# A change to a kernel

A Trainium2 kernel in Tile for eight cores. Each change is traced through the code before it is run; then its result is given, and at the end why.

## The inputs

From the reference program:

~~~python
D_MODEL = 1024
BATCH = 1
SEQ = 1024
DEPTH = 1
N_META = 16
Q_BLOCK = 128
N_DIFF_HEADS = 4
DIFF_QK_DIM = 64
DIFF_V_DIM = 2 * DIFF_QK_DIM
DIFF_WIDTH = N_DIFF_HEADS * DIFF_V_DIM
N_SB_HEADS = 8
SB_HEAD_DIM = 64
SB_WIDTH = N_SB_HEADS * SB_HEAD_DIM
MIX_WIDTH = DIFF_WIDTH + SB_WIDTH
PROJ_SIZES = (
    N_DIFF_HEADS * 2 * DIFF_QK_DIM,
    N_DIFF_HEADS * 2 * DIFF_QK_DIM,
    N_DIFF_HEADS * DIFF_V_DIM,
    N_SB_HEADS * SB_HEAD_DIM,
    N_SB_HEADS * SB_HEAD_DIM,
    N_SB_HEADS * SB_HEAD_DIM,
)
PROJ_WIDTH = sum(PROJ_SIZES)
D_FF = 2816
CONV_WIDTH = 3
EPS = 1e-6
kernel_name = "hymba_diffattn_stickbreaking_convffn"
_drawn_inputs = setup_float32
def setup_float32(seed: int = 0) -> dict:
    key = jax.random.key(0)
    ks = jax.random.split(key, 16)
    f32 = jnp.float32
    nrm = lambda k, shape, s: jax.random.normal(k, shape, f32) * s
    return {
        "x": nrm(ks[0], (BATCH, SEQ, D_MODEL), 1.0),
        "meta_tokens": nrm(ks[1], (N_META, D_MODEL), 1.0),
        "g_attn": 1.0 + nrm(ks[2], (DEPTH, D_MODEL), 0.02),
        "w_in": nrm(ks[3], (DEPTH, D_MODEL, PROJ_WIDTH), D_MODEL ** -0.5),
        "lam_q1": nrm(ks[4], (DEPTH, DIFF_QK_DIM), 0.1),
        "lam_k1": nrm(ks[5], (DEPTH, DIFF_QK_DIM), 0.1),
        "lam_q2": nrm(ks[6], (DEPTH, DIFF_QK_DIM), 0.1),
        "lam_k2": nrm(ks[7], (DEPTH, DIFF_QK_DIM), 0.1),
        "g_diff": 1.0 + nrm(ks[8], (DEPTH, DIFF_V_DIM), 0.02),
        "g_sb": 1.0 + nrm(ks[9], (DEPTH, SB_HEAD_DIM), 0.02),
        "w_out": nrm(ks[10], (DEPTH, MIX_WIDTH, D_MODEL), MIX_WIDTH ** -0.5),
        "g_ffn": 1.0 + nrm(ks[11], (DEPTH, D_MODEL), 0.02),
        "w_up": nrm(ks[12], (DEPTH, D_MODEL, 2 * D_FF), D_MODEL ** -0.5),
        "conv_w": nrm(ks[13], (DEPTH, CONV_WIDTH, 2 * D_FF), CONV_WIDTH ** -0.5),
        "conv_b": nrm(ks[14], (DEPTH, 2 * D_FF), 0.01),
        "w_down": nrm(ks[15], (DEPTH, D_FF, D_MODEL), D_FF ** -0.5),
        "g_final": 1.0 + nrm(jax.random.fold_in(key, 99), (D_MODEL,), 0.02),
    }
def setup_float32(seed=0):
    import zlib
    import numpy as np
    out = dict(_drawn_inputs(seed))
    spreads = {}
    factors = {'lam_k1': 3.76,
     'lam_q2': 3.955,
     'g_diff': 5.873,
     'g_sb': 4.522,
     'g_ffn': 4.637,
     'conv_b': 8.0,
     'g_final': 2.858}
    for name, (base, spread) in spreads.items():
        noise = np.random.default_rng([zlib.crc32(name.encode()), seed]).standard_normal(out[name].shape)
        drawn = base * np.exp(spread * noise) if base else spread * noise
        out[name] = __import__('jax').numpy.asarray(drawn.astype(out[name].dtype))
    for name, factor in factors.items():
        out[name] = (out[name] * factor).astype(out[name].dtype)
    return out
def setup_inputs():
    return {k: jnp.asarray(v).astype(jnp.bfloat16) for k, v in setup_float32(0).items()}
~~~

## The kernel

This version passes the check below.

~~~python
import math
import numpy as np
import ml_dtypes
from concourse import mybir
import concourse.bass as bass
BF = mybir.dt.bfloat16
F32 = mybir.dt.float32
ALU = mybir.AluOpType
ACT = mybir.ActivationFunctionType
AX = mybir.AxisListType
ENG = mybir.EngineType
P = 128
L = 1040
LP = 1152
NM = 16
D = 1024
KC = D // P
DFF = 2816
NJ = DFF // P
NT = 9
EPS = 1e-6
LAM_INIT = 0.8 - 0.6 * math.exp(-0.3 * 0)
NEG = -1e30
TH = 64
T = TH + 2
CW = 512
CLO = (NM, NM + CW)
NP_ = NJ // 2
def input_shard_spec():
    return {}
def _tables():
    bf = ml_dtypes.bfloat16
    r = np.arange(P)
    mask_s = np.where(r[None, :] > r[:, None], NEG, 0.0)
    mask_t = np.where(r[:, None] > r[None, :], NEG, 0.0)
    mask_ts = np.where(r[:, None] >= r[None, :], NEG, 0.0)
    nincl = np.where(r[:, None] >= r[None, :], -1.0, 0.0)
    w = np.zeros((P, 256))
    w[:, 128] = 1.0
    w[:, 160] = 1.0
    b64 = np.kron(np.eye(2), np.ones((64, 64))) / 64.0
    b128 = np.ones((P, P)) / 128.0
    b1024 = np.ones((P, P)) / 1024.0
    parts = (("mask_ts", mask_ts), ("mask_s", mask_s), ("mask_t", mask_t), ("nincl", nincl), ("w", w),
             ("b64", b64), ("b128", b128), ("b1024", b1024))
    const = np.concatenate([a for _, a in parts], axis=1)
    offs = {}
    o = 0
    for name, a in parts:
        offs[name] = (o, a.shape[1])
        o += a.shape[1]
    t = np.arange(L)
    hi, lo = (t // 8) * 8, t % 8
    alq = np.zeros((8, 4, L))
    alk = np.zeros((8, 4, L))
    sel = np.zeros((8, P, T + 2))
    for c in range(8):
        s = 4.0 ** -(c // 2 + 1)
        alq[c, 0] = 1
        alq[c, 1] = 1
        alq[c, 2] = -s * hi
        alq[c, 3] = -s * lo
        alk[c, 0] = s * hi
        alk[c, 1] = s * lo
        alk[c, 2] = 1
        alk[c, 3] = 1
        for j in range(TH):
            sel[c, j, 2 + j] = 1.0
        for j in range(2):
            sel[c, TH + j, j] = 1.0 if c == 0 else 0.0
            sel[c, TH + 2 + j, j] = 0.0 if c == 0 else 1.0
        sel[c, :, T] = (r // 64 == c % 2)
    ksel = np.zeros((64, LP))
    blk = np.arange(LP) // P
    for rr in range(9):
        ksel[rr] = np.where(rr > blk, -1.0, 0.0)
        ksel[32 + rr] = ksel[rr]
    return ksel.astype(bf), np.eye(P).astype(bf), const.astype(bf), offs, alq.astype(bf), alk.astype(bf), sel.astype(bf)
def kernel(tc, ins, outs):
    nc = tc.nc
    out = outs[0]
    V, S, G, TE, SP = nc.vector, nc.scalar, nc.gpsimd, nc.tensor, nc.sync
    ksel, idt, const, offs, alq, alk, selt = _tables()
    ksel_d = nc.inline_tensor(ksel, name="k_ksel")
    id_d = nc.inline_tensor(idt, name="k_id")
    const_d = nc.inline_tensor(const, name="k_const")
    alq_d = nc.inline_tensor(alq, name="k_alq")
    alk_d = nc.inline_tensor(alk, name="k_alk")
    sel_d = nc.inline_tensor(selt, name="k_sel")
    x = ins["x"].rearrange("o s d -> (o s) d")
    meta = ins["meta_tokens"]
    w_in = ins["w_in"].rearrange("o k n -> (o k) n").rearrange("(c p) n -> p c n", p=P)
    w_up = ins["w_up"].rearrange("o k n -> (o k) n").rearrange("(c p) n -> p c n", p=P)
    w_out = ins["w_out"].rearrange("o k n -> (o k) n").rearrange("(c p) n -> p c n", p=P)
    w_dn = ins["w_down"].rearrange("o k n -> (o k) n").rearrange("(c p) n -> p c n", p=P)
    cp = tc.alloc_tile_pool(name="const", bufs=1)
    mp = tc.alloc_tile_pool(name="main", bufs=1)
    pp = tc.alloc_tile_pool(name="psum", bufs=1, space=bass.MemoryType.PSUM)
    def wtile():
        return pp.tile([P, 512], F32, name="w", tag="w", bufs=5)
    def acctile():
        return pp.tile([P, 512], F32, name="acc", tag="acc", bufs=3)
    ctx = tc.manual_schedule()
    ctx.__enter__()
    idb = cp.tile([P, P], BF, name="idb")
    ident = idb[:]
    cst = cp.tile([P, const.shape[1]], BF, name="cst")
    def C(name):
        o, n = offs[name]
        return cst[:, o:o + n]
    w_off = offs["w"][0]
    ga = cp.tile([8, P], BF, name="ga")
    wv = mp.tile([P, KC, 192], BF, name="wv", tag="wv")
    wqk = mp.tile([P, KC, 256], BF, name="wqk", tag="wqk")
    row = lambda ap: ap.rearrange("o (c p) -> (o c) p", p=P)
    warm = mp.tile([P, 512], BF, name="warm", tag="spA")
    V.memset(warm[:], 0.0)
    apid = nc.scalar.partition_id()
    gpid = nc.gpsimd.partition_id()
    S.dma_start(ga[:], row(ins["g_attn"]))
    S.dma_start(wv[:, :, 64:192], w_in[:, :, bass.ds((apid >> 1) * 128 + 1024, 128)])
    S.dma_start(wv[:, :, 0:64], w_in[:, :, bass.ds(apid * 64 + 2560, 64)])
    S.preload_act_table(ACT.Softplus)
    G.dma_start(wqk[:, :, 0:64], w_in[:, :, bass.ds(gpid * 64, 64)])
    G.dma_start(wqk[:, :, 64:128], w_in[:, :, bass.ds(gpid * 64 + 1536, 64)])
    xa = mp.tile([P, 4, D], BF, name="xa", tag="xa")
    xb = mp.tile([P, 4, D], BF, name="xb", tag="xb")
    x8 = mp.tile([P, D], BF, name="x8", tag="x8")
    xt = [xa[:, i, :] for i in range(4)] + [xb[:, i, :] for i in range(4)] + [x8[:]]
    for i in range(NT):
        if i == 0:
            SP.dma_start(xt[i][0:NM, :], meta[:, :])
            SP.dma_start(xt[i][NM:P, :], x[0:P - NM, :])
        else:
            n = P if i < 8 else NM
            SP.dma_start(xt[i][:n, :], x[P * i - NM:P * i - NM + n, :])
        if i == 0:
            SP.dma_start(idb[:], id_d[:, :])
        if i == 3:
            spid = nc.sync.partition_id()
            SP.dma_start(wqk[:, :, 128:192], w_in[:, :, bass.ds(spid * 64 + 512, 64)])
            SP.dma_start(wqk[:, :, 192:256], w_in[:, :, bass.ds(spid * 64 + 2048, 64)])
    pw = pp.tile([P, 512], F32, name="w", tag="w", bufs=5)
    for i in range(12):
        TE.matmul(pw[:], lhsT=warm[:, 0:P], rhs=warm[:], start=True, stop=True)
    qk4 = mp.tile([P, 4, LP], BF, name="qk4", tag="qk4")
    q_aug, k_aug, q_s, k_st = (qk4[:, i, :] for i in range(4))
    V.memset(q_aug[64:128, :], 0.0)
    V.memset(k_aug[64:128, :], 0.0)
    V.memset(k_aug[96:97, :], 1.0)
    V.memset(q_s[0:64, :], 0.0)
    V.memset(k_aug[0:64, L:], 0.0)
    V.memset(k_st[64:128, L:], 0.0)
    epsc = cp.tile([P, 1], F32, name="epsc")
    V.memset(epsc[:], EPS)
    nhalf = cp.tile([P, 1], F32, name="nhalf")
    V.memset(nhalf[:], -0.5)
    ones = cp.tile([P, P], BF, name="ones")
    V.memset(ones[:], 1.0)
    vec = cp.tile([P, 256], BF, name="vec")
    V.memset(vec[:], 0.0)
    sel = cp.tile([P, T + 2], BF, name="sel")
    emask = cp.tile([P, 1], F32, name="emask")
    lamt = cp.tile([P, 4, 64], BF, name="lamt")
    xo = [cp.tile([P, D], BF, name="xoA"), cp.tile([P, D], BF, name="xoB")]
    SP.dma_start(q_aug[64:68, :L], alq_d[bass.ds(spid, 1), :, :].rearrange("o r l -> (o r) l"))
    SP.dma_start(k_aug[64:68, :L], alk_d[bass.ds(spid, 1), :, :].rearrange("o r l -> (o r) l"))
    SP.dma_start(k_st[0:64, :], ksel_d[:, :])
    SP.dma_start(cst[:], const_d[:, :])
    wo_t = mp.tile([P, KC, D], BF, name="wo_t", tag="wo")
    cw = ins["conv_w"].rearrange("o k n -> (o k) n")
    smalls = [(sel[:], sel_d[bass.ds(spid, 1), :, :].rearrange("o r l -> (o r) l")),
              (vec[8:16, 0:P], row(ins["g_ffn"])),
              (vec[16:17, 0:P], ins["g_diff"][:, :]),
              (vec[17:18, 0:64], ins["g_sb"][:, :]),
              (vec[17:18, 64:128], ins["g_sb"][:, :]),
              (vec[18:62, 0:P], row(ins["conv_b"])),
              (vec[62:106, 0:P], row(cw[0:1, :])),
              (vec[0:44, P:256], row(cw[1:2, :])),
              (vec[44:88, P:256], row(cw[2:3, :])),
              (vec[88:96, P:256], ins["g_final"].rearrange("(c p) -> c p", p=P))]
    for i, nm in enumerate(("lam_q1", "lam_q2", "lam_k1", "lam_k2")):
        smalls.append((lamt[:, i, :], ins[nm][0:1, :].broadcast_to([P, 64])))
    smalls += [(xo[0][0:TH, :], x[bass.ds(spid * TH, TH), :]),
               (xo[0][TH:TH + 2, :], meta[NM - 2:NM, :]),
               (xo[0][TH + 2:TH + 4, :], x[bass.ds(((spid + 15) % 16) * TH + TH - 2, 2), :]),
               (xo[1][0:T, :], x[bass.ds(spid * TH + (CW - 2), T), :])]
    for c in range(0, KC, 2):
        SP.dma_start(wo_t[:, c:c + 2, :], w_out[:, c:c + 2, :])
        for dst, src in smalls[:4]:
            SP.dma_start(dst, src)
        smalls = smalls[4:]
    for dst, src in smalls:
        SP.dma_start(dst, src)
    wu_t = {}
    wd_t = {}
    def load_up(g, view):
        wu_t[g] = view
        for h in range(2):
            for c in range(0, KC, 4):
                SP.dma_start(view[:, c:c + 4, h, :], w_up[:, c:c + 4, h * DFF + g * 256:h * DFF + (g + 1) * 256])
    def load_dn(g, view):
        vs = view if isinstance(view, list) else [view[:, 0, :], view[:, 1, :]]
        wd_t[g] = vs
        for j in range(2):
            SP.dma_start(vs[j], w_dn[:, g * 2 + j, :])
    def up_tile(tag):
        return mp.tile([P, KC, 2, 256], BF, name="wu", tag=tag)[:]
    def dn_tile(tag):
        return mp.tile([P, 2, D], BF, name="wd", tag=tag)[:]
    NE = 6
    for g in range(NE):
        load_up(g, up_tile(f"wu{g}"))
        load_dn(g, dn_tile(f"wd{g}"))
    pg = wtile()
    TE.matmul(pg[:, 0:8], lhsT=ga[:], rhs=idb[0:8, 0:8], start=True, stop=True)
    g_attn = cp.tile([P, 8], F32, name="g_attn")
    V.tensor_copy(g_attn[:], pg[:, 0:8])
    def wv_scale():
        for c in range(KC):
            V.tensor_scalar(wv[:, c, :], wv[:, c, :], g_attn[:, c:c + 1], None, op0=ALU.mult)
    xnT = mp.tile([P, KC, L], BF, name="xnT", tag="xnT")
    vall = mp.tile([P, NT, 258], BF, name="vall", tag="vall")
    V.memset(vall[:, 8, 0:256], 0.0)
    V.memset(vall[:, :, 256:257], 1.0)
    mtok = lambda i: P if i < 8 else NM
    rss = {}
    def norm_t(i):
        n = mtok(i)
        ss = mp.tile([P, 1], F32, name="ss", tag="ss", bufs=9)
        junk = mp.tile([P, D], BF, name="junk", tag="junk", bufs=1)
        S.activation(junk[:n, :], xt[i][:n, :], ACT.Square, accum_out=ss[:n, :])
        rs = mp.tile([P, 1], F32, name="rs", tag="rs", bufs=9)
        ms = mp.tile([P, 1], F32, name="ms", tag="ms", bufs=9)
        G.tensor_scalar(ms[:n, :], ss[:n, :], 1.0 / D, EPS, op0=ALU.mult, op1=ALU.add)
        G.tensor_tensor(rs[:n, :], ms[:n, :], nhalf[:n, 0:1], op=ALU.pow)
        rss[i] = rs
    dgs = {}
    def diag(i):
        n = mtok(i)
        dg = mp.tile([P, P], BF, name="dg", tag="dg", bufs=5)
        V.tensor_scalar(dg[:n, :n], idb[:n, :n], rss[i][:n, :], None, op0=ALU.mult)
        dgs[i] = dg
    def trans(i):
        n = mtok(i)
        dg = dgs[i]
        for h in range(2):
            pt = wtile()
            ptv = pt[:].rearrange("p (c t) -> p c t", c=4)
            for c in range(4):
                cc = h * 4 + c
                TE.matmul(ptv[:, c, :n], lhsT=xt[i][:n, cc * P:(cc + 1) * P], rhs=dg[:n, :n], start=True, stop=True)
            if h == 1 and i % 2 == 1:
                S.activation(xnT[:, h * 4:h * 4 + 4, i * P:i * P + n], ptv[:, :, :n], ACT.Copy)
            else:
                V.tensor_copy(xnT[:, h * 4:h * 4 + 4, i * P:i * P + n], ptv[:, :, :n])
    def vproj(i):
        n = mtok(i)
        pv = wtile()
        for c in range(KC):
            TE.matmul(pv[:n, :192], lhsT=xnT[:, c, i * P:i * P + n], rhs=wv[:, c, :], start=c == 0, stop=c == KC - 1)
        S.activation(vall[:n, i, 64:256], pv[:n, :192], ACT.Copy)
        G.tensor_copy(vall[:n, i, 0:64], vall[:n, i, 64:128])
    def qk_group(lo, hi):
        n = hi - lo
        pq = acctile()
        for c in range(KC):
            TE.matmul(pq[:, :n], lhsT=wqk[:, c, 0:128], rhs=xnT[:, c, lo:hi], start=(c == 0), stop=(c == KC - 1))
        V.tensor_scalar(q_s[64:128, lo:hi], pq[64:128, :n], 0.125, None, op0=ALU.mult)
        V.tensor_scalar(q_aug[0:64, lo:hi], pq[0:64, :n], 0.125, None, op0=ALU.mult)
        pk = acctile()
        for c in range(KC):
            TE.matmul(pk[:, :n], lhsT=wqk[:, c, 128:256], rhs=xnT[:, c, lo:hi], start=(c == 0), stop=(c == KC - 1))
        S.activation(k_st[64:128, lo:hi], pk[64:128, :n], ACT.Copy)
        S.activation(k_aug[0:64, lo:hi], pk[0:64, :n], ACT.Copy)
    def blocks(ch):
        lo = CLO[ch]
        res = []
        for b in range(5 if ch == 0 else 9):
            q0 = max(lo, b * P)
            c0 = q0 - lo
            n = CW - c0
            diag = b * P + P > lo
            m0 = q0 - b * P
            dn = min(P - m0, n) if diag else 0
            res.append((b, c0, n, m0, dn))
        return res
    spA = mp.tile([P, 1408], BF, name="spA", tag="spA")
    spB = mp.tile([P, 3456], BF, name="spB", tag="spB")
    sp_ap = {}
    def z_mm(pz, ch, b, c0, n, m0, dn, stop):
        q0 = CLO[ch] + c0
        TE.matmul(pz[:, :n], lhsT=k_st[:, b * P:(b + 1) * P], rhs=q_s[:, q0:q0 + n], start=True, stop=stop and not dn)
        if dn:
            TE.matmul(pz[:, :dn], lhsT=ident, rhs=C("mask_ts")[:, m0:m0 + dn], start=False, stop=stop)
    def z_ext(pz, stop):
        TE.matmul(pz[:, 16:18], lhsT=k_st[:, 0:P], rhs=q_s[:, 14:16], start=True, stop=False)
        TE.matmul(pz[:, 16:18], lhsT=ident, rhs=C("mask_ts")[:, 14:16], start=False, stop=stop)
    zoff = [0, 0]
    def z_units(ch):
        def unit(b, c0, n, m0, dn):
            buf = (spA, spB)[ch]
            o = zoff[ch]
            pz = wtile()
            z_mm(pz, ch, b, c0, n, m0, dn, True)
            nn = n
            if ch == 0 and b == 4:
                z_ext(pz, True)
                nn = n + 2
            S.activation(buf[:, o:o + nn], pz[:, :nn], ACT.Softplus)
            sp_ap[ch, b] = buf[:, o:o + nn]
            zoff[ch] += nn
        return [lambda a=a: unit(*a) for a in blocks(ch)]
    NMX = {0: 5, 1: 4}
    mpart = [mp.tile([P, 5, 3], F32, name=f"mpart{i}") for i in range(2)]
    negm = [mp.tile([P, 5], BF, name=f"negm{i}") for i in range(2)]
    for ch in range(2):
        V.memset(mpart[ch][:], -3e38)
        V.memset(negm[ch][:], 0.0)
    def max_units(ch):
        def unit(i, q0, qn, kend, pi, k0):
            kn = min(512, kend - k0)
            ps = wtile()
            m0 = max(k0, kend - qn)
            has = m0 < k0 + kn
            TE.matmul(ps[:qn, :kn], lhsT=q_aug[:, q0:q0 + qn], rhs=k_aug[:, k0:k0 + kn], start=True, stop=not has)
            if has:
                TE.matmul(ps[:qn, m0 - k0:kn], lhsT=ident[:, :qn], rhs=C("mask_s")[:, m0 - kend + qn:k0 + kn - kend + qn],
                          start=False, stop=True)
            V.reduce_max(mpart[ch][:qn, i, pi:pi + 1], ps[:qn, :kn], axis=AX.X)
        us = []
        for i in range(NMX[ch]):
            q0 = CLO[ch] + i * P if i < 4 else 0
            qn = P if i < 4 else NM
            kend = q0 + qn
            for pi, k0 in enumerate(range(0, kend, 512)):
                us.append(lambda a=(i, q0, qn, kend, pi, k0): unit(*a))
        us.append(lambda: V.tensor_reduce(negm[ch][:, 0:NMX[ch]], mpart[ch][:, 0:NMX[ch], :], axis=AX.X, op=ALU.max, negate=True))
        return us
    def run(us):
        for u in us:
            u()
    def weave(*lists):
        items = []
        for li, us in enumerate(lists):
            for k, u in enumerate(us):
                items.append(((k + 0.5) / len(us), li, u))
        for _, _, u in sorted(items, key=lambda t: t[:2]):
            u()
    def max_put(ch):
        lo = CLO[ch]
        pm = wtile()
        for i in range(4):
            TE.matmul(pm[:, i * P:(i + 1) * P], lhsT=negm[ch][:, i:i + 1].broadcast_to([P, P]), rhs=ident, start=True, stop=True)
        V.tensor_copy(q_aug[96:97, lo:lo + CW], pm[96:97, :])
        if ch == 0:
            pe = wtile()
            TE.matmul(pe[:, 0:NM], lhsT=negm[ch][:, 4:5].broadcast_to([P, P]), rhs=idb[:, 0:NM], start=True, stop=True)
            V.tensor_copy(q_aug[96:97, 0:NM], pe[96:97, 0:NM])
    def h_pass(ch):
        pc = acctile()
        bl = blocks(ch)
        for b, c0, n, m0, dn in bl:
            TE.matmul(pc[:, c0:], lhsT=cst[:, w_off + 128 - b:w_off + 256 - b], rhs=sp_ap[ch, b][:, :n],
                      start=b == bl[0][0], stop=b == bl[-1][0])
        hq = q_s[0:64, CLO[ch]:CLO[ch] + CW]
        V.tensor_copy(hq, pc[0:64, :])
        V.tensor_tensor(hq[32:64, :], pc[32:64, :], hq[32:64, :], op=ALU.subtract)
    slotA = cp.tile([P, 8, 2, T], BF, name="slotA")
    recvA = cp.tile([P, 8, 2, T], BF, name="recvA")
    slotB = [cp.tile([P, 8, T], BF, name=f"slotB{i}") for i in range(2)]
    recvB = [cp.tile([P, 8, T], BF, name=f"recvB{i}") for i in range(2)]
    slot = [[slotA[:, :, 0, :], slotA[:, :, 1, :]], [t[:] for t in slotB]]
    recv = [[recvA[:, :, 0, :], recvA[:, :, 1, :]], [t[:] for t in recvB]]
    def to_slot(ch, ty, writer):
        sl = slot[ch][ty]
        writer(sl[:, :, 2:T], lambda a: a[:, 0:CW].rearrange("p (s t) -> p s t", s=8))
        put_halo(ch, ty)
    def put_halo(ch, ty):
        sl = slot[ch][ty]
        V.tensor_copy(sl[:, 1:8, 0:2], sl[:, 0:7, TH:T])
        if ch == 1:
            V.tensor_copy(sl[:, 0, 0:2], slot[0][ty][:, 7, TH:T])
    LAGA = 2
    def sb_pass(ch):
        bl = blocks(ch)
        po = acctile()
        pbs = {}
        def score(k):
            b, c0, n, m0, dn = bl[k]
            last = b == bl[-1][0]
            ps = wtile()
            z_mm(ps, ch, b, c0, n, m0, dn, False)
            TE.matmul(ps[:, :n], lhsT=C("nincl"), rhs=sp_ap[ch, b][:, :n], start=False, stop=True)
            nn = n
            if ch == 0 and last:
                z_ext(ps, False)
                TE.matmul(ps[:, 16:18], lhsT=C("nincl"), rhs=sp_ap[ch, b][:, 16:18], start=False, stop=True)
                nn = n + 2
            pb = mp.tile([P, 528], BF, name="pb", tag="pb", bufs=4)
            S.activation(pb[:, :nn], ps[:, :nn], ACT.Exp)
            pbs[k] = pb
        def val(k):
            b, c0, n, m0, dn = bl[k]
            sv = lambda bb: vall[:, bb, 0:128]
            TE.matmul(po[:, c0:], lhsT=sv(b), rhs=pbs[k][:, :n], start=k == 0, stop=k == len(bl) - 1)
            if ch == 0 and k == len(bl) - 1:
                pe = wtile()
                TE.matmul(pe[:, 0:2], lhsT=sv(0), rhs=pbs[k][:, 16:18], start=True, stop=True)
                V.tensor_scalar(slot[0][1][:, 0, 0:2], pe[:, 0:2], emask[:, 0:1], None, op0=ALU.mult)
        for k in range(len(bl) + LAGA):
            if k < len(bl):
                score(k)
            if k >= LAGA:
                val(k - LAGA)
        to_slot(ch, 1, lambda o, v: V.tensor_scalar(o, v(po), emask[:, 0:1], None, op0=ALU.mult))
    def diff_pass(ch, hooks={}, tail=None):
        bl = blocks(ch)
        lo = CLO[ch]
        pa = [acctile()[:, 0:258].rearrange("p (j d) -> p j d", j=2) for _ in range(2)]
        pbs = {}
        ext = {}
        def score(k):
            b, c0, n, m0, dn = bl[k]
            ps = wtile()
            TE.matmul(ps[:, :n], lhsT=k_aug[:, b * P:(b + 1) * P], rhs=q_aug[:, lo + c0:lo + CW], start=True, stop=not dn)
            if dn:
                TE.matmul(ps[:, :dn], lhsT=ident, rhs=C("mask_t")[:, m0:m0 + dn], start=False, stop=True)
            nn = n
            if ch == 0 and k == len(bl) - 1:
                TE.matmul(ps[:, 16:18], lhsT=k_aug[:, 0:P], rhs=q_aug[:, 14:16], start=True, stop=False)
                TE.matmul(ps[:, 16:18], lhsT=ident, rhs=C("mask_t")[:, 14:16], start=False, stop=True)
                nn = n + 2
            pb = mp.tile([P, 528], BF, name="pb", tag="pb", bufs=4)
            if c0:
                G.memset(pb[:, 0:16], 0.0)
            S.activation(pb[:, 16:16 + nn], ps[:, :nn], ACT.Exp)
            pbs[k] = pb
        def val(k):
            b, c0, n, m0, dn = bl[k]
            last = k == len(bl) - 1
            for j in range(c0 // P, 4):
                o = 16 + j * P - c0
                p0 = 0 if o >= 16 else 96
                TE.matmul(pa[j // 2][p0:P, j % 2, :], lhsT=pbs[k][:, o + p0:o + P], rhs=vall[:, b, 128:257],
                          start=k == 0 and j % 2 == 0, stop=False)
            for h in range(2):
                if k == len(bl) - 3 + 2 * h:
                    TE.matmul(pa[h][:, 0, 0:1], lhsT=cst[:, w_off:w_off + P], rhs=ones[:, 0:1], start=False, stop=True)
            if ch == 0 and last:
                pe = wtile()
                TE.matmul(pe[:, 0:2], lhsT=ones[:], rhs=pbs[k][:, 32:34], start=True, stop=True)
                TE.matmul(pe[:, 2:4], lhsT=vall[:, 0, 128:256], rhs=pbs[k][:, 32:34], start=True, stop=True)
                ext["pe"] = pe
        for k in range(len(bl) + LAGA):
            if k < len(bl):
                score(k)
            if k >= LAGA:
                val(k - LAGA)
            if k in hooks:
                hooks[k]()
        rl = mp.tile([P, 6], F32, name="rl", tag="rl", bufs=1)
        on = mp.tile([P, 4, P], BF, name="on", tag="on", bufs=1)
        if ch == 0:
            V.reciprocal(rl[:, 4:6], ext["pe"][:, 0:2])
            V.tensor_tensor(slot[0][0][:, 0, 0:2], ext["pe"][:, 2:4], rl[:, 4:6], op=ALU.mult)
        pt = [wtile(), wtile()]
        for h in range(2):
            V.reciprocal(rl[:, 2 * h:2 * h + 2], pa[h][:, :, 128])
            for j in range(2):
                if h == 0:
                    S.activation(on[:, j, :], pa[0][:, j, 0:P], ACT.Copy, scale=rl[:, j:j + 1])
                else:
                    V.tensor_scalar(on[:, 2 + j, :], pa[1][:, j, 0:P], rl[:, 2 + j:3 + j], None, op0=ALU.mult)
            for j in range(2):
                TE.matmul(pt[h][:, j * P:(j + 1) * P], lhsT=on[:, 2 * h + j, :], rhs=ident, start=True, stop=True)
        sl = slot[ch][0]
        for h in range(2):
            o, v = sl[:, 4 * h:4 * h + 4, 2:T], pt[h][:, 0:256].rearrange("p (s t) -> p s t", s=4)
            if h == 0:
                S.activation(o, v, ACT.Copy)
            else:
                V.tensor_copy(o, v)
        if ch == 1:
            S.preload_act_table(ACT.Silu)
        put_halo(ch, 0)
    def wqk_scale():
        for c in range(KC):
            V.tensor_scalar(wqk[:, c, :], wqk[:, c, :], g_attn[:, c:c + 1], None, op0=ALU.mult)
    norm_t(0)
    norm_t(1)
    diag(0)
    trans(0)
    norm_t(2)
    diag(1)
    trans(1)
    norm_t(3)
    wv_scale()
    diag(2)
    vproj(0)
    trans(2)
    norm_t(4)
    vproj(1)
    diag(3)
    trans(3)
    norm_t(5)
    norm_t(6)
    diag(4)
    wqk_scale()
    diag(5)
    trans(4)
    vproj(2)
    norm_t(7)
    norm_t(8)
    vproj(3)
    diag(6)
    trans(5)
    qk_group(0, 512)
    vproj(4)
    diag(7)
    diag(8)
    trans(6)
    qk_group(512, 640)
    vproj(5)
    trans(7)
    trans(8)
    weave(z_units(0), max_units(0))
    vproj(6)
    vproj(7)
    qk_group(640, 1040)
    vproj(8)
    load_up(6, up_tile("xa"))
    load_dn(6, dn_tile("wqk"))
    load_up(7, up_tile("xb"))
    load_dn(7, [mp.tile([P, D], BF, name="wd7a", tag="x8")[:], mp.tile([P, D], BF, name="wd7b", tag="wv")[:]])
    load_dn(9, dn_tile("junk"))
    wux = mp.tile([P, 2, KC, 2, 256], BF, name="wux", tag="xnT")
    load_up(8, wux[:, 0])
    load_up(9, wux[:, 1])
    V.tensor_copy(emask[:], sel[:, T:T + 1])
    h_pass(0)
    weave(z_units(1), max_units(1))
    max_put(0)
    pt = wtile()
    TE.matmul(pt[:, 0:P], lhsT=vec[:, 0:P], rhs=ident, start=True, stop=True)
    TE.matmul(pt[:, P:256], lhsT=vec[:, P:256], rhs=ident, start=True, stop=True)
    vcol = cp.tile([P, 256], F32, name="vcol")
    V.tensor_copy(vcol[:], pt[:, 0:256])
    g_ffn = vcol[:, 8:16]
    gds = cp.tile([P, 2], F32, name="gds")
    V.tensor_scalar(gds[:, 0:1], vcol[:, 16:17], 1.0 - LAM_INIT, None, op0=ALU.mult)
    V.tensor_copy(gds[:, 1:2], vcol[:, 17:18])
    cb = vcol[:, 18:62]
    cws = [vcol[:, 62:106], vcol[:, 128:172], vcol[:, 172:216]]
    g_fin = vcol[:, 216:224]
    gff = cp.tile([P, KC, T], BF, name="gff")
    V.tensor_copy(gff[:], g_ffn[:, :, None].broadcast_to([P, KC, T]))
    gfi = cp.tile([P, KC, TH], BF, name="gfi")
    V.tensor_copy(gfi[:], g_fin[:, :, None].broadcast_to([P, KC, TH]))
    lprod = cp.tile([P, 2, 64], F32, name="lprod")
    V.tensor_tensor(lprod[:], lamt[:, 0:2, :], lamt[:, 2:4, :], op=ALU.mult)
    lsum = cp.tile([P, 2], F32, name="lsum")
    V.tensor_reduce(lsum[:], lprod[:], axis=AX.X, op=ALU.add)
    S.preload_act_table_set("natural_log_exp_and_others")
    sb_pass(0)
    h_pass(1)
    max_put(1)
    diff_pass(0)
    lam_e = cp.tile([P, 2], F32, name="lam_e")
    S.activation(lam_e[:], lsum[:], ACT.Exp)
    nlam = cp.tile([P, 1], F32, name="nlam")
    V.tensor_sub(nlam[:], lam_e[:, 1:2], lam_e[:, 0:1])
    V.tensor_scalar(nlam[:], nlam[:], -LAM_INIT, None, op0=ALU.add)
    st = [{}, {}]
    def rms_col(src, n):
        me = mp.tile([P, 12], F32, name="me", tag="me", bufs=2)
        V.tensor_scalar(me[:T, :n], src, EPS, None, op0=ALU.add)
        rm = mp.tile([P, 12], BF, name="rm", tag="rm", bufs=2)
        G.tensor_tensor(rm[:T, :n], me[:T, :n], nhalf[:T, 0:1].broadcast_to([T, n]), op=ALU.pow)
        return rm
    def mix_alloc(ch):
        s = st[ch]
        s["cat"] = mp.tile([P, 8, T], BF, name="cat", tag="cat", bufs=1)
        s["sq"] = mp.tile([P, 8, T], BF, name="sq", tag="sq", bufs=1)
        s["mT"] = mp.tile([P, 8, T], BF, name="mT", tag="mT", bufs=1)
        s["rr"] = [None, None]
        s["hp"] = [None, None]
        s["hT"] = mp.tile([P, 8, T], BF, name=f"hT{ch}")
    def mix_a(ch, ty):
        s = st[ch]
        rv = recv[ch][ty]
        hs = slice(4 * ty, 4 * ty + 4)
        cat = s["cat"][:, hs, :]
        if ty == 0:
            V.scalar_tensor_tensor(cat, rv[:, 1::2, :], nlam[:, 0:1], rv[:, 0::2, :], op0=ALU.mult, op1=ALU.add)
        else:
            V.tensor_add(cat, rv[:, 0::2, :], rv[:, 1::2, :])
        V.tensor_tensor(s["sq"][:, hs, :], cat, cat, op=ALU.mult)
    def mix_ms0():
        s = st[0]
        rln = mp.tile([P, 8, T], F32, name="rln", tag="rln", bufs=1)
        for h in range(2):
            pt = wtile()
            TE.matmul(pt[:, :4 * T], lhsT=C("b128" if h == 0 else "b64"), rhs=s["sq"][:, 4 * h:4 * h + 4, :], start=True, stop=True)
            S.activation(rln[:, 4 * h:4 * h + 4, :].rearrange("p a t -> p (a t)"), pt[:, :4 * T], ACT.Ln, bias=epsc[:])
        S.activation(rln[:], rln[:], ACT.Exp, scale=-0.5)
        s["rr"] = [rln[:, 0:4, :], rln[:, 4:8, :]]
    def mix_ms1(ty):
        s = st[1]
        pt = wtile()
        for c in range(4):
            if ty == 0:
                TE.matmul(pt[:T, c:c + 1], lhsT=s["sq"][:, c, :], rhs=C("b128")[:, 0:1], start=True, stop=True)
            else:
                TE.matmul(pt[:T, 2 * c:2 * c + 2], lhsT=s["sq"][:, 4 + c, :], rhs=C("b64")[:, 0::64], start=True, stop=True)
        n = 4 if ty == 0 else 8
        s["rm", ty] = rms_col(pt[:T, 0:n], n)
    def mix_rr1(ty):
        s = st[1]
        rm = s["rm", ty]
        pr = wtile()
        for c in range(4):
            if ty == 0:
                TE.matmul(pr[:, c * T:(c + 1) * T], lhsT=rm[:T, c:c + 1].broadcast_to([T, P]), rhs=idb[:T, :T], start=True, stop=True)
            else:
                for u in range(2):
                    TE.matmul(pr[u * 64:(u + 1) * 64, c * T:(c + 1) * T],
                              lhsT=rm[:T, 2 * c + u:2 * c + u + 1].broadcast_to([T, 64]), rhs=idb[:T, :T], start=True, stop=True)
        s["rr"][ty] = pr[:, :4 * T].rearrange("p (c t) -> p c t", c=4)
    def mix_m(ch, ty):
        s = st[ch]
        hs = slice(4 * ty, 4 * ty + 4)
        V.scalar_tensor_tensor(s["mT"][:, hs, :], s["cat"][:, hs, :], gds[:, ty:ty + 1], s["rr"][ty], op0=ALU.mult, op1=ALU.mult)
    def mix_x(ch, h):
        s = st[ch]
        hp = s["hp"][h] = acctile()
        for n_ in range(4):
            sl = slice((h * 4 + n_) * P, (h * 4 + n_ + 1) * P)
            dst = hp[:, n_ * T:(n_ + 1) * T]
            if ch == 0:
                TE.matmul(dst, lhsT=xo[0][:TH + 4, sl], rhs=sel[:TH + 4, 0:T], start=n_ == 0, stop=False)
            else:
                TE.matmul(dst, lhsT=xo[1][:T, sl], rhs=idb[:T, 0:T], start=n_ == 0, stop=False)
    def mix_b(ch, h, tys, last):
        s = st[ch]
        hp = s["hp"][h]
        cs = [4 * ty + c for ty in tys for c in range(4)]
        for n_ in range(4):
            sl = slice((h * 4 + n_) * P, (h * 4 + n_ + 1) * P)
            for c in cs:
                TE.matmul(hp[:, n_ * T:(n_ + 1) * T], lhsT=wo_t[:, c, sl], rhs=s["mT"][:, c, :], start=False,
                          stop=last and c == cs[-1] and n_ == 3)
    def mix_be(ch, h):
        s = st[ch]
        hp = s["hp"][h]
        hs = slice(4 * h, 4 * h + 4)
        if h == 0:
            s["sq2"] = mp.tile([P, 8, T], BF, name="sq2", tag="sq", bufs=1)
        hT, sq2 = s["hT"], s["sq2"]
        V.tensor_copy(hT[:, hs, :].rearrange("p a t -> p (a t)"), hp[:, :4 * T])
        V.tensor_tensor(sq2[:, hs, :], hT[:, hs, :], hT[:, hs, :], op=ALU.mult)
    def mix_c(ch):
        s = st[ch]
        hg = mp.tile([P, 8, T], BF, name="hg", tag="cat", bufs=1)
        V.tensor_tensor(hg[:], s["hT"][:], gff[:], op=ALU.mult)
        pss = wtile()
        s["hg"] = hg
        if ch == 0:
            for n_ in range(KC):
                TE.matmul(pss[:, :T], lhsT=C("b1024"), rhs=s["sq2"][:, n_, :], start=n_ == 0, stop=n_ == KC - 1)
            r2 = mp.tile([P, T], F32, name="r2", tag="r2")
            r2b = mp.tile([P, T], BF, name="r2b", tag="r2b")
            S.activation(r2[:], pss[:, :T], ACT.Ln, bias=epsc[:])
            S.activation(r2b[:], r2[:], ACT.Exp, scale=-0.5)
            s["r2"] = r2b[:]
        else:
            for n_ in range(KC):
                TE.matmul(pss[:T, 0:1], lhsT=s["sq2"][:, n_, :], rhs=C("b1024")[:, 0:1], start=n_ == 0, stop=n_ == KC - 1)
            s["rm2"] = rms_col(pss[:T, 0:1], 1)
    def mix_d(ch):
        s = st[ch]
        if ch == 1:
            pr = wtile()
            TE.matmul(pr[:, :T], lhsT=s["rm2"][:T, 0:1].broadcast_to([T, P]), rhs=idb[:T, :T], start=True, stop=True)
            s["r2"] = pr[:, :T]
        xn2 = mp.tile([P, 8, T], BF, name=f"xn2{ch}")
        V.tensor_tensor(xn2[:], s["hg"][:], s["r2"][:, None, :].broadcast_to([P, 8, T]), op=ALU.mult)
        s["xn2"] = xn2
    def ffn_start(ch):
        s = st[ch]
        s["y"] = acctile()
        for n_ in range(KC):
            TE.matmul(s["y"][:, n_ * TH:(n_ + 1) * TH], lhsT=ident, rhs=s["hT"][:, n_, 2:T], start=n_ == 0, stop=False)
        s["a"] = {}
    def up(ch, g):
        s = st[ch]
        pu = wtile()
        puv = pu[:, 0:4 * T].rearrange("p (a t) -> p a t", a=4)
        for a in range(4):
            jj, h = a // 2, a % 2
            for c in range(KC):
                TE.matmul(puv[:, a, :], lhsT=wu_t[g][:, c, h, jj * P:(jj + 1) * P], rhs=s["xn2"][:, c, :],
                          start=c == 0, stop=c == KC - 1)
        s["pu", g] = pu
    def up_post(ch, g):
        s = st[ch]
        pu = s["pu", g]
        u2 = mp.tile([P, 2, 2, TH], BF, name="u2", tag="u2", bufs=4)
        u0 = mp.tile([P, 2, 2, TH], BF, name="u0", tag="u0", bufs=3)
        m1 = mp.tile([P, 2, 2, TH], BF, name="m1", tag="m1", bufs=2)
        m2 = mp.tile([P, 2, 2, TH], BF, name="m2", tag="m2", bufs=2)
        pv4 = pu[:, 0:4 * T].rearrange("p (j h t) -> p j h t", j=2, h=2)
        for a in range(4):
            jj, h = a // 2, a % 2
            k = h * NJ + 2 * g + jj
            S.activation(u0[:, jj, h, :], pv4[:, jj, h, 0:TH], ACT.Identity, scale=cws[0][:, k:k + 1], bias=cb[:, k:k + 1])
        for m, tap in ((m1, 1), (m2, 2)):
            wb = cws[tap].rearrange("p (h j) -> p j h", h=2)[:, 2 * g:2 * g + 2, :, None].broadcast_to([P, 2, 2, TH])
            V.tensor_tensor(m[:], pv4[:, :, :, tap:tap + TH], wb, op=ALU.mult)
        V.tensor_tensor(m1[:], m1[:], u0[:], op=ALU.add)
        V.tensor_tensor(u2[:], m1[:], m2[:], op=ALU.add)
        s["u2", g] = u2
    def glu(ch, g):
        s = st[ch]
        u2 = s["u2", g]
        sg = mp.tile([P, 2, TH], BF, name="sg", tag="sg", bufs=3)
        S.activation(sg[:], u2[:, :, 0], ACT.Silu)
        a = mp.tile([P, 2, TH], BF, name="act", tag="act", bufs=6)
        V.tensor_tensor(a[:], sg[:], u2[:, :, 1], op=ALU.mult)
        s["a"][g] = a
    def down(ch, g):
        s = st[ch]
        for jj in range(2):
            for n_ in range(KC):
                TE.matmul(s["y"][:, n_ * TH:(n_ + 1) * TH], lhsT=wd_t[g][jj][:, n_ * P:(n_ + 1) * P], rhs=s["a"][g][:, jj, :],
                          start=False, stop=g == NP_ - 1 and jj == 1 and n_ == KC - 1)
    def fin_a(ch):
        s = st[ch]
        yv = s["y"][:].rearrange("p (c t) -> p c t", c=KC)
        s["ysq"] = mp.tile([P, KC, TH], BF, name="ysq", tag="sq", bufs=1)
        S.activation(s["ysq"][:], yv, ACT.Square)
        s["yg"] = mp.tile([P, KC, TH], BF, name="yg", tag="mT", bufs=1)
        V.tensor_tensor(s["yg"][:], yv, gfi[:], op=ALU.mult)
    def fin_b(ch):
        s = st[ch]
        ps = wtile()
        for hc in range(2):
            for n_ in range(KC):
                TE.matmul(ps[hc * TH:(hc + 1) * TH, 0:1], lhsT=s["ysq"][:, n_, :], rhs=ones[:, 0:1], start=n_ == 0, stop=n_ == KC - 1)
        fm = mp.tile([P, 1], F32, name="fm", tag="fm")
        V.tensor_scalar(fm[:], ps[:, 0:1], 1.0 / D, EPS, op0=ALU.mult, op1=ALU.add)
        s["fr"] = mp.tile([P, 1], F32, name="fr", tag="fr")
        G.tensor_tensor(s["fr"][:], fm[:], nhalf[:, 0:1], op=ALU.pow)
        s["yp"] = [wtile(), wtile()]
        for n_ in range(KC):
            hc, u = n_ // 4, n_ % 4
            TE.matmul(s["yp"][u // 2][hc * TH:(hc + 1) * TH, (u % 2) * P:(u % 2 + 1) * P], lhsT=s["yg"][:, n_, :], rhs=ident,
                      start=True, stop=True)
    def fin_c(ch):
        s = st[ch]
        s["yo"] = mp.tile([P, 512], BF, name="yo", tag=f"yo{ch}")
        V.tensor_scalar(s["yo"][:, 0:256], s["yp"][0][:, 0:256], s["fr"][:, 0:1], None, op0=ALU.mult)
        S.activation(s["yo"][:, 256:512], s["yp"][1][:, 0:256], ACT.Copy, scale=s["fr"][:, 0:1])
    def store(ch, every, eng):
        ov = out.rearrange("o (z r t) d -> (o z) t r d", z=2, r=8)
        for hc in range(2):
            eng[hc].dma_start(ov[ch, :, :, hc * 512:(hc + 1) * 512], every[hc * TH:(hc + 1) * TH, :, :])
    cctx = tc.collective(replica_groups=[list(range(8))], shared_outs=[recvA[:], recvB[0][:], recvB[1][:]], sems=3)
    cc = cctx.__enter__()
    r0, r1, r2 = cc.sems
    fl = lambda t: t[:].rearrange("p r y t -> p r (y t)")
    i0 = cc.remote_dma_broadcast_einops(fl(recvA), fl(slotA), remote_sem=r0, rearrange="R p S f -> S p R f")
    sb_pass(1)
    i1 = cc.remote_dma_broadcast_einops(recvB[1][:], slotB[1][:], remote_sem=r1, rearrange="R p S f -> S p R f")
    def hook_a():
        cc.wait_inc(r0, i0, acquire=[recvA[:]])
        mix_alloc(0)
        mix_a(0, 0)
        mix_a(0, 1)
        mix_ms0()
    def hook_m():
        mix_m(0, 0)
        mix_m(0, 1)
    def hook_b(h):
        mix_x(0, h)
        mix_b(0, h, (0, 1), True)
        mix_be(0, h)
    diff_pass(1, {3: hook_a, 5: hook_m, 6: lambda: hook_b(0), 7: lambda: hook_b(1), 8: lambda: mix_c(0), 10: lambda: mix_d(0)})
    i2 = cc.remote_dma_broadcast_einops(recvB[0][:], slotB[0][:], remote_sem=r2, rearrange="R p S f -> S p R f")
    ffn_start(0)
    seq = [(c, g) for c in range(2) for g in range(NP_)]
    LAG = 4
    ev = [None, None]
    def send(ch, tag, eng):
        ev[ch] = mp.tile([P, 8, 512], BF, name=f"ev{ch}", tag=tag)
        with tc.collective(replica_groups=[list(range(8))], shared_outs=[ev[ch][:]], sems=1) as c2:
            (rv,) = c2.sems
            inc = c2.remote_dma_broadcast_einops(ev[ch][:], st[ch]["yo"][:], remote_sem=rv, repeat="R p f -> S p R f")
            c2.wait_inc(rv, inc, acquire=[ev[ch][:]])
        store(ch, ev[ch], eng)
    for i in range(len(seq) + LAG):
        if i == 0:
            cc.wait_inc(r1, i1, acquire=[recvB[1][:]])
            mix_alloc(1)
            mix_a(1, 1)
        if i == NP_:
            ffn_start(1)
        if i < len(seq):
            up(*seq[i])
        if i == 1:
            mix_ms1(1)
            mix_x(1, 0)
            mix_x(1, 1)
        if i == 4:
            mix_rr1(1)
            mix_m(1, 1)
        if i == 5:
            mix_ms1(0)
        if i == 7:
            mix_rr1(0)
            mix_m(1, 0)
        if i == 8:
            for h in range(2):
                mix_b(1, h, (0,), True)
                mix_be(1, h)
        if i == 9:
            mix_c(1)
        if i == 10:
            mix_d(1)
        if i < len(seq):
            up_post(*seq[i])
        if 1 <= i <= len(seq):
            glu(*seq[i - 1])
        if i == 2:
            cc.wait_inc(r2, i2, acquire=[recvB[0][:]])
            mix_a(1, 0)
            cctx.__exit__(None, None, None)
            late = [up_tile("qk4"), dn_tile("spB"), dn_tile("spA")]
            V.memset(late[0][0:1, 0, 0, 0:1], 0.0)
            load_up(10, late[0])
            load_dn(8, late[1])
            load_dn(10, late[2])
        if i == 5:
            mix_b(1, 0, (1,), False)
            mix_b(1, 1, (1,), False)
        if i >= LAG:
            down(*seq[i - LAG])
        if i == NP_ + LAG:
            fin_a(0)
        if i == NP_ + LAG + 2:
            fin_b(0)
        if i == NP_ + LAG + 3:
            fin_c(0)
            send(0, "wo", (SP, SP))
    fin_a(1)
    fin_b(1)
    fin_c(1)
    send(1, "wu0", (SP, S))
    ctx.__exit__(None, None, None)
    pp.release()
    mp.release()
    cp.release()
~~~

## The check

Each version is built for the chip and then run in the instruction-level simulator with its race detector on. The run must end, and the outputs must be finite and agree with the reference within bounds. A version can fail by a data race, a semaphore race, a deadlock, NaN or inf, wrong values, a read of memory that it has not written, or a refusal by the build. The simulator fills memory that was never written with NaN and refuses most reads of bytes that still belong to an earlier tile. Tile gives a tile its slot at its first write; tiles of one tag take their slots in the order in which the code first writes them, while other ready work may be reordered; a deadlock over slots is found when the kernel is built.

## Change 1, to the kernel above

~~~diff
--- before.py
+++ after.py
@@ -347,6 +347,13 @@
                 items.append(((k + 0.5) / len(us), li, u))
         for _, _, u in sorted(items, key=lambda t: t[:2]):
             u()
+    def sched(*lists):
+        items = []
+        for li, (pos, step, us) in enumerate(lists):
+            for k, u in enumerate(us):
+                items.append((pos + step * k, li, u))
+        for _, _, u in sorted(items, key=lambda t: t[:2]):
+            u()
     def max_put(ch):
         lo = CLO[ch]
         pm = wtile()
@@ -382,9 +389,9 @@
         if ch == 1:
             V.tensor_copy(sl[:, 0, 0:2], slot[0][ty][:, 7, TH:T])
     LAGA = 2
-    def sb_pass(ch):
+    def sb_steps(ch):
         bl = blocks(ch)
-        po = acctile()
+        st_ = {}
         pbs = {}
         def score(k):
             b, c0, n, m0, dn = bl[k]
@@ -403,21 +410,26 @@
         def val(k):
             b, c0, n, m0, dn = bl[k]
             sv = lambda bb: vall[:, bb, 0:128]
+            if k == 0:
+                st_["po"] = acctile()
+            po = st_["po"]
             TE.matmul(po[:, c0:], lhsT=sv(b), rhs=pbs[k][:, :n], start=k == 0, stop=k == len(bl) - 1)
             if ch == 0 and k == len(bl) - 1:
                 pe = wtile()
                 TE.matmul(pe[:, 0:2], lhsT=sv(0), rhs=pbs[k][:, 16:18], start=True, stop=True)
                 V.tensor_scalar(slot[0][1][:, 0, 0:2], pe[:, 0:2], emask[:, 0:1], None, op0=ALU.mult)
-        for k in range(len(bl) + LAGA):
+        def step(k):
             if k < len(bl):
                 score(k)
             if k >= LAGA:
                 val(k - LAGA)
-        to_slot(ch, 1, lambda o, v: V.tensor_scalar(o, v(po), emask[:, 0:1], None, op0=ALU.mult))
-    def diff_pass(ch, hooks={}, tail=None):
+        def fin():
+            to_slot(ch, 1, lambda o, v: V.tensor_scalar(o, v(st_["po"]), emask[:, 0:1], None, op0=ALU.mult))
+        return [lambda k=k: step(k) for k in range(len(bl) + LAGA)] + [fin]
+    def diff_steps(ch):
         bl = blocks(ch)
         lo = CLO[ch]
-        pa = [acctile()[:, 0:258].rearrange("p (j d) -> p j d", j=2) for _ in range(2)]
+        pa = []
         pbs = {}
         ext = {}
         def score(k):
@@ -439,6 +451,8 @@
         def val(k):
             b, c0, n, m0, dn = bl[k]
             last = k == len(bl) - 1
+            if k == 0:
+                pa.extend(acctile()[:, 0:258].rearrange("p (j d) -> p j d", j=2) for _ in range(2))
             for j in range(c0 // P, 4):
                 o = 16 + j * P - c0
                 p0 = 0 if o >= 16 else 96
@@ -452,38 +466,39 @@
                 TE.matmul(pe[:, 0:2], lhsT=ones[:], rhs=pbs[k][:, 32:34], start=True, stop=True)
                 TE.matmul(pe[:, 2:4], lhsT=vall[:, 0, 128:256], rhs=pbs[k][:, 32:34], start=True, stop=True)
                 ext["pe"] = pe
-        for k in range(len(bl) + LAGA):
+        def step(k):
             if k < len(bl):
                 score(k)
             if k >= LAGA:
                 val(k - LAGA)
-            if k in hooks:
-                hooks[k]()
-        rl = mp.tile([P, 6], F32, name="rl", tag="rl", bufs=1)
-        on = mp.tile([P, 4, P], BF, name="on", tag="on", bufs=1)
-        if ch == 0:
-            V.reciprocal(rl[:, 4:6], ext["pe"][:, 0:2])
-            V.tensor_tensor(slot[0][0][:, 0, 0:2], ext["pe"][:, 2:4], rl[:, 4:6], op=ALU.mult)
-        pt = [wtile(), wtile()]
-        for h in range(2):
-            V.reciprocal(rl[:, 2 * h:2 * h + 2], pa[h][:, :, 128])
-            for j in range(2):
-                if h == 0:
+        fs = {}
+        def fin1():
+            rl = mp.tile([P, 6], F32, name="rl", tag="rl", bufs=1)
+            on = fs["on"] = mp.tile([P, 4, P], BF, name="on", tag="on", bufs=1)
+            if ch == 0:
+                V.reciprocal(rl[:, 4:6], ext["pe"][:, 0:2])
+                V.tensor_tensor(slot[0][0][:, 0, 0:2], ext["pe"][:, 2:4], rl[:, 4:6], op=ALU.mult)
+            for h in range(2):
+                V.reciprocal(rl[:, 2 * h:2 * h + 2], pa[h][:, :, 128])
+            for j in range(4):
+                if j < 2:
                     S.activation(on[:, j, :], pa[0][:, j, 0:P], ACT.Copy, scale=rl[:, j:j + 1])
                 else:
-                    V.tensor_scalar(on[:, 2 + j, :], pa[1][:, j, 0:P], rl[:, 2 + j:3 + j], None, op0=ALU.mult)
-            for j in range(2):
-                TE.matmul(pt[h][:, j * P:(j + 1) * P], lhsT=on[:, 2 * h + j, :], rhs=ident, start=True, stop=True)
-        sl = slot[ch][0]
-        for h in range(2):
-            o, v = sl[:, 4 * h:4 * h + 4, 2:T], pt[h][:, 0:256].rearrange("p (s t) -> p s t", s=4)
-            if h == 0:
-                S.activation(o, v, ACT.Copy)
-            else:
-                V.tensor_copy(o, v)
-        if ch == 1:
-            S.preload_act_table(ACT.Silu)
-        put_halo(ch, 0)
+                    V.tensor_scalar(on[:, j, :], pa[1][:, j - 2, 0:P], rl[:, j:j + 1], None, op0=ALU.mult)
+        def fin2():
+            pt = fs["pt"] = [wtile(), wtile()]
+            for h in range(2):
+                for j in range(2):
+                    TE.matmul(pt[h][:, j * P:(j + 1) * P], lhsT=fs["on"][:, 2 * h + j, :], rhs=ident, start=True, stop=True)
+            sl = slot[ch][0]
+            for h in range(2):
+                o, v = sl[:, 4 * h:4 * h + 4, 2:T], pt[h][:, 0:256].rearrange("p (s t) -> p s t", s=4)
+                if h == 0:
+                    S.activation(o, v, ACT.Copy)
+                else:
+                    V.tensor_copy(o, v)
+            put_halo(ch, 0)
+        return [lambda k=k: step(k) for k in range(len(bl) + LAGA)] + [fin1, fin2]
     def wqk_scale():
         for c in range(KC):
             V.tensor_scalar(wqk[:, c, :], wqk[:, c, :], g_attn[:, c:c + 1], None, op0=ALU.mult)
@@ -524,11 +539,9 @@
     vproj(5)
     trans(7)
     trans(8)
-    weave(z_units(0), max_units(0))
-    vproj(6)
-    vproj(7)
     qk_group(640, 1040)
-    vproj(8)
+    sched((0, 1, z_units(0) + [lambda: h_pass(0)] + z_units(1)), (0.5, 0.8, max_units(0) + [lambda: max_put(0)] + max_units(1)),
+          (0.7, 3, [lambda i=i: vproj(i) for i in (6, 7, 8)]))
     load_up(6, up_tile("xa"))
     load_dn(6, dn_tile("wqk"))
     load_up(7, up_tile("xb"))
@@ -538,9 +551,6 @@
     load_up(8, wux[:, 0])
     load_up(9, wux[:, 1])
     V.tensor_copy(emask[:], sel[:, T:T + 1])
-    h_pass(0)
-    weave(z_units(1), max_units(1))
-    max_put(0)
     pt = wtile()
     TE.matmul(pt[:, 0:P], lhsT=vec[:, 0:P], rhs=ident, start=True, stop=True)
     TE.matmul(pt[:, P:256], lhsT=vec[:, P:256], rhs=ident, start=True, stop=True)
@@ -562,10 +572,7 @@
     lsum = cp.tile([P, 2], F32, name="lsum")
     V.tensor_reduce(lsum[:], lprod[:], axis=AX.X, op=ALU.add)
     S.preload_act_table_set("natural_log_exp_and_others")
-    sb_pass(0)
-    h_pass(1)
-    max_put(1)
-    diff_pass(0)
+    sched((0, 1, sb_steps(0)), (0.5, 1, diff_steps(0)), (3.7, 1.5, [lambda: max_put(1), lambda: h_pass(1)]))
     lam_e = cp.tile([P, 2], F32, name="lam_e")
     S.activation(lam_e[:], lsum[:], ACT.Exp)
     nlam = cp.tile([P, 1], F32, name="nlam")
@@ -633,7 +640,7 @@
         V.scalar_tensor_tensor(s["mT"][:, hs, :], s["cat"][:, hs, :], gds[:, ty:ty + 1], s["rr"][ty], op0=ALU.mult, op1=ALU.mult)
     def mix_x(ch, h):
         s = st[ch]
-        hp = s["hp"][h] = acctile()
+        hp = s["hp"][h] = acctile() if ch or not h else wtile()
         for n_ in range(4):
             sl = slice((h * 4 + n_) * P, (h * 4 + n_ + 1) * P)
             dst = hp[:, n_ * T:(n_ + 1) * T]
@@ -769,9 +776,10 @@
     cc = cctx.__enter__()
     r0, r1, r2 = cc.sems
     fl = lambda t: t[:].rearrange("p r y t -> p r (y t)")
+    incs = {}
     i0 = cc.remote_dma_broadcast_einops(fl(recvA), fl(slotA), remote_sem=r0, rearrange="R p S f -> S p R f")
-    sb_pass(1)
-    i1 = cc.remote_dma_broadcast_einops(recvB[1][:], slotB[1][:], remote_sem=r1, rearrange="R p S f -> S p R f")
+    def send_sb():
+        incs[1] = cc.remote_dma_broadcast_einops(recvB[1][:], slotB[1][:], remote_sem=r1, rearrange="R p S f -> S p R f")
     def hook_a():
         cc.wait_inc(r0, i0, acquire=[recvA[:]])
         mix_alloc(0)
@@ -785,9 +793,15 @@
         mix_x(0, h)
         mix_b(0, h, (0, 1), True)
         mix_be(0, h)
-    diff_pass(1, {3: hook_a, 5: hook_m, 6: lambda: hook_b(0), 7: lambda: hook_b(1), 8: lambda: mix_c(0), 10: lambda: mix_d(0)})
-    i2 = cc.remote_dma_broadcast_einops(recvB[0][:], slotB[0][:], remote_sem=r2, rearrange="R p S f -> S p R f")
+    d1 = diff_steps(1)
+    sb1 = sb_steps(1) + [send_sb]
+    D0 = len(sb1) - 3.5
+    sched((0, 1, sb1), (D0, 1, d1[:-2]), (D0 + 3.2, 1, [hook_a]), (D0 + 5.2, 1, [hook_m]),
+          (D0 + 6.2, 1, [lambda: hook_b(0), lambda: hook_b(1)]), (D0 + 8.4, 1, [lambda: mix_c(0)]), (D0 + 10.2, 1, [lambda: mix_d(0)]))
+    d1[-2]()
     ffn_start(0)
+    def send_diff():
+        incs[2] = cc.remote_dma_broadcast_einops(recvB[0][:], slotB[0][:], remote_sem=r2, rearrange="R p S f -> S p R f")
     seq = [(c, g) for c in range(2) for g in range(NP_)]
     LAG = 4
     ev = [None, None]
@@ -800,13 +814,17 @@
         store(ch, ev[ch], eng)
     for i in range(len(seq) + LAG):
         if i == 0:
-            cc.wait_inc(r1, i1, acquire=[recvB[1][:]])
+            cc.wait_inc(r1, incs[1], acquire=[recvB[1][:]])
             mix_alloc(1)
             mix_a(1, 1)
         if i == NP_:
             ffn_start(1)
         if i < len(seq):
             up(*seq[i])
+        if i == 0:
+            d1[-1]()
+            send_diff()
+            S.preload_act_table(ACT.Silu)
         if i == 1:
             mix_ms1(1)
             mix_x(1, 0)
@@ -832,7 +850,7 @@
         if 1 <= i <= len(seq):
             glu(*seq[i - 1])
         if i == 2:
-            cc.wait_inc(r2, i2, acquire=[recvB[0][:]])
+            cc.wait_inc(r2, incs[2], acquire=[recvB[0][:]])
             mix_a(1, 0)
             cctx.__exit__(None, None, None)
             late = [up_tile("qk4"), dn_tile("spB"), dn_tile("spA")]
~~~

### Trace

1. Hunks in order.
- `sched` is added: units sorted by `pos + step * k`.
- `sb_pass` becomes `sb_steps`. `po` (tag `acc`, 3 buffers) is first written in `val(0)`, and the `to_slot` evacuation becomes a last unit, `fin`.
- `diff_pass` becomes `diff_steps`. `pa` (two `acc` tiles) moves into `val(0)`. `fin1` evacuates `pa`; `fin2` transposes and fills the slot; the Silu preload leaves.
- Phase 1: `qk_group(640, 1040)` moves up, and z, max, `h_pass(0)`, `max_put(0)` and `vproj(6..8)` are interleaved.
- Phase 2: `sb_steps(0)`, `diff_steps(0)`, `max_put(1)`, `h_pass(1)` are interleaved.
- `mix_x(0,1)` takes a `w` tile.
- Phase 3: `sb_steps(1)`, the send on `r1`, and `diff_steps(1)` with hooks are interleaved. `fin2` and the send on `r2` move into trip 0 of the FFN loop, with the Silu preload.

2. Phase 1 data. `z_units(0)` sits at 0 to 4, `h_pass(0)` at 5, `z_units(1)` at 6 to 14. Does `h_pass(0)` spoil rows that a later score needs to be zero? It writes `q_s[0:64, 16:528]`. `z_units(1)` reads columns 528 to 1040, still zero from `V.memset(q_s[0:64, :], 0.0)`. The two columns 14:16 used by `z_ext` lie below 16. `h_pass(0)` reads `sp_ap[0, b]`, all five filled by position 4.

3. Phase 1 max part. `max_units(0)` has 1+1+1+2+1 units and a reduction, so 7, from 0.5 to 5.3; `max_put(0)` is at 6.1 and `max_units(1)` starts at 6.9. Row 96 of `q_aug` is written in columns 0:528 only, and `max_units(1)` reads 528 upwards. `k_aug` up to 1040 comes from `qk_group(640, 1040)`, issued earlier, whose `xnT` columns are filled by `trans(5)` to `trans(8)`. `vproj` at 0.7, 3.7 and 6.7 fills `vall` blocks 6 to 8, and the loads that reuse `wv` and `xnT` follow the schedule. Sound.

4. Phase 2 positions. `blocks(0)` has 5 entries, so `sb_steps(0)` has steps 0 to 6 and `fin` at 7. `diff_steps(0)` has steps at 0.5 to 6.5, `fin1` at 7.5, `fin2` at 8.5. From `(3.7, 1.5, [lambda: max_put(1), lambda: h_pass(1)])`, `max_put(1)` is at 3.7 and `h_pass(1)` at 5.2.

5. Tag `pb`, 4 buffers, now shared by two passes. Writes go s0, d0, s1, d1, then s2 at position 2, before `val(0)` of the sb pass reads s0. Does s2 lock up? It is written by `S.activation(pb[:, :nn], ps[:, :nn], ACT.Exp)` on ScalarE, and s0 is freed by a TensorE matmul that follows score(2)'s matmuls and does not need s2. With each engine following its own order, ScalarE stalls, TensorE reaches `val(0)`, s0 is freed. d2 waits likewise, at `G.memset` on GpSimd, for d0. On separate queues this is a stall and not a cycle; only a scheduler placing everything in one global order would stop here.

6. Tag `acc`, 3 buffers, in phase 2. At position 2, step 2 runs `val(0)`, writing `po`: one slot. At 2.5, diff step 2 runs `val(0)` with k=0, c0=0, j from 0 to 3, writing both `pa` tiles: three slots. The earlier `pq`, `pk` and `pc` tiles are already evacuated, so all three slots are in use and none is spare.

7. What frees them? `po` takes `val(1)` at 3, `val(2)` at 4, `val(3)` at 5, `val(4)` with `stop` at 6, and its last reader is the `tensor_scalar` in `fin` at 7. `pa` is last read in `fin1` at 7.5. No `acc` slot can be released before position 7.

8. At 5.2 `h_pass(1)` calls `pc = acctile()` and its first matmul writes `pc[:, c0:]`: a fourth `acc` tile. That matmul must wait for the release of `po`, whose reader needs the matmul of `val(4)` at 6, later in the text and on the same engine. Is there a way out as in step 5? Here the waiting write and the matmul that the reader of `po` needs are both TensorE instructions. The Trainium skill's TensorE page says MATMULs start and complete in program order and that the reorder window pulls only LDWEIGHTS ahead. If the order written is the order issued, TensorE waits at `pc` for `po`, and `po` waits for TensorE.

9. May the scheduler lift `val(4)` over the blocked matmul? The data would allow it: `val(4)` reads `pbs[4]`, scored at 4, and nothing in `sb_steps(0)` or `diff_steps(0)` needs `h_pass(1)`. The whole kernel, though, runs under `ctx = tc.manual_schedule()`, whose name says the order is kept as written; its body is not printed. Before the change, `po` was closed before `h_pass(1)` and `pc` before `pa`, so at most three `acc` tiles were ever open in text order.

10. Phase 3, `acc`. `sb1` has 11 steps, `fin` at 11 and the send at 12; D0 = 13 − 3.5 = 9.5. `pa` is first written at 11.5, after `po` is read at 11. `hook_b(0)` at 15.7 takes the third slot, and `hook_b(1)` at 16.7 takes `w`, evacuated within the hook. `ffn_start(0)` takes the slot left by `hp[0]`, and `mix_x(1, 0)` and `mix_x(1, 1)` follow `fin1`, which freed both `pa` tiles. Three fit here at every point.

11. Semaphores and reads in phase 3. `incs[1]` is set at position 12, before `cc.wait_inc(r1, incs[1], ...)` in trip 0. `incs[2]` is set by `send_diff()` in trip 0, before the wait in trip 2. `r0`, `r1` and `r2` each have one sender kind and one wait. `fin2` at trip 0 fills `slotB[0]`, including the halo from `slot[0][0][:, 7]` written in phase 2, before the send. Each of these names is set ahead of its use.

12. Activation tables and operands. Silu is preloaded after the last Ln and Exp of channel 0 and after `fin2`'s Copy. The moved instructions keep their operand shapes, and `mix_x` into a `w` tile uses 4·66 = 264 fp32 columns, inside one bank.

13. Weighing. The only fault found is the fourth `acc` tile at 5.2, with three open until 7 and the matmul that the reader of `po` needs behind it on TensorE. It is met while slots are assigned, before any value is computed. It disappears only if the manual schedule lets TensorE work pass a blocked earlier matmul. The forecast is a slot deadlock found at the build.

Verdict before the run: it deadlocks (chance of passing: 29 in 100).

### Result

The version deadlocked.

~~~text
concourse.bass_interp.DeadlockException: Deadlock detected!
Tile acc_907 (needed by I-908, InstMatmult from kernel.py::371) is waiting for a slot of tag 'acc' (without tag= or offset=, a tile's tag is its name) of pool 'psum' (bufs=3); all of that tag's slots are held by acc_847, acc_855, acc_856.
If the tiles on a line above must be live at the same time, raise bufs= for their tag or give some of them another tag.
Core 0, ins I-909, InstMatmult from kernel.py::371 deadlocked waiting for instruction I-908, InstMatmult from kernel.py::371 to start in instruction I-909
Core 0, ins I-910, InstMatmult from kernel.py::371 deadlocked waiting for instruction I-909, InstMatmult from kernel.py::371 to start in instruction I-910
Core 0, ins I-915, InstMatmult from kernel.py::371 deadlocked waiting for instruction I-913, InstMatmult from kernels/tile_own_9
~~~

## Trying a fix

Steps 6 to 9 found it: acc_907, likely pc of h_pass(1), needs a slot while acc_847, acc_855 and acc_856, likely po and both pa tiles, hold all three. Tag w can hold this briefly used tile and keep position 5.2.

~~~diff
--- before.py
+++ after.py
@@ -366,5 +366,5 @@
             V.tensor_copy(q_aug[96:97, 0:NM], pe[96:97, 0:NM])
     def h_pass(ch):
-        pc = acctile()
+        pc = wtile() if ch else acctile()
         bl = blocks(ch)
         for b, c0, n, m0, dn in bl:
~~~

Phase 2 then opens only po and the two pa tiles in acc. The new w tile is written by nine matmuls and emptied by the two Vector instructions that follow, before the last scores and pe need slots. Score tiles drain through ScalarE, so five w buffers should suffice. Its width is still one bank. Phase 3 was never reached and may hide a second slot or ordering fault, but its acc count stays within three. Chance of passing: 85 in 100.

The patched version passed the check.

The run confirms that a `w` tile for `pc` cures the fault and that phase 3 fits; the patched version was not run on a chip. Position 5.2 and the interleaving stay; given up is one of five `w` buffers while `pc` lives. The forecast's "before the last scores and pe need slots" is half false: the last scores come at 4 and 4.5, ahead of 5.2; only the `pe` tiles, at 6 and 6.5, come later.

## Why change 1 failed

The message reports the wait at line 371, by the patch's hunk header the matmul of `h_pass`: a further tile of a tag waits for a release when all `bufs` slots are held. Where each engine issues its instructions in the order written, no such wait ends if the release needs a later instruction of the engine that waits. In the passing kernel order protected the same `pc = acctile()`: `sb_pass(0)` ended before `h_pass(1)`, and `diff_pass(0)` opened `pa` after it. `h_pass(0)` may keep `acc`, since neither `po` nor `pa` is open then.

On a chip. The build stops while the instructions are being ordered, so no program exists and nothing reaches a chip.

The trace in hindsight. The forecast was right, and steps 6 to 8 decided it. Step 9 rested on the unprinted body of `tc.manual_schedule()`; the deadlock settles that doubt, since `val(4)` was not lifted over the blocked matmul. The patched version keeps four `pb` buffers and passes, which bears out step 5: they stall and do not lock up. It also passes with phase 3 as step 10 counted it.

To carry over. When passes that ran one after another are interleaved under a manual schedule, list for each tag the first write and last read of every tile by schedule position, and include small helpers slipped between them; the live count must not exceed `bufs` where the release needs a later instruction of the engine that waits.
